# A change to a kernel

A Trainium2 kernel in raw Bass. Each change is traced through the code before it is run; then its result is given, and at the end why.

## The reference

~~~python
import jax, jax.numpy as jnp
from jax import lax
import numpy as np
D_MODEL = 1024
BATCH = 1
SEQ = 512
DEPTH = 1
HEAD_DIM = 64
SB_HEADS = 8
DIL_GROUPS = ((128, 1), (512, 4), (2048, 16))
DIL_KV_HEADS = 4
DIL_Q_HEADS = DIL_KV_HEADS * len(DIL_GROUPS)
D_FF = 2816
ROPE_THETA = 10000.0
RMS_EPS = 1e-6
Q_BLOCK = 128
SB_W = SB_HEADS * HEAD_DIM
DQ_W = DIL_Q_HEADS * HEAD_DIM
DKV_W = DIL_KV_HEADS * HEAD_DIM
IN_SIZES = (SB_W, SB_W, SB_W, DQ_W, DKV_W, DKV_W, 2 * D_MODEL)
IN_WIDTH = SB_W * 3 + DQ_W + 2 * DKV_W + 2 * D_MODEL
kernel_name = "hybrid_stickbreak_dilated_macaron"
def rmsnorm(x, g):
    xf = x.astype(jnp.float32)
    y = xf * lax.rsqrt(jnp.mean(xf * xf, axis=-1, keepdims=True) + RMS_EPS)
    return (y * g.astype(jnp.float32)).astype(x.dtype)
def swiglu(h, w1, w3, w2):
    return (jax.nn.silu(h @ w1) * (h @ w3)) @ w2
def split_heads(t, n):
    b, s, _ = t.shape
    return t.reshape(b, s, n, HEAD_DIM).transpose(0, 2, 1, 3)
def merge_heads(t):
    b, h, s, dh = t.shape
    return t.transpose(0, 2, 1, 3).reshape(b, s, h * dh)
def rope(t):
    s, dh = t.shape[2], t.shape[3]
    half = dh // 2
    inv_freq = ROPE_THETA ** (-jnp.arange(half, dtype=jnp.float32) / half)
    ang = jnp.arange(s, dtype=jnp.float32)[:, None] * inv_freq[None, :]
    cos, sin = jnp.cos(ang), jnp.sin(ang)
    tf = t.astype(jnp.float32)
    t1, t2 = tf[..., :half], tf[..., half:]
    out = jnp.concatenate([t1 * cos - t2 * sin, t2 * cos + t1 * sin], axis=-1)
    return out.astype(t.dtype)
def stick_breaking_attention(q, k, v):
    s_len = q.shape[2]
    scale = HEAD_DIM ** -0.5
    outs = []
    for i in range(s_len // Q_BLOCK):
        t0, end = i * Q_BLOCK, (i + 1) * Q_BLOCK
        qb, kb, vb = q[:, :, t0:end], k[:, :, :end], v[:, :, :end]
        z = jnp.einsum('bhqd,bhkd->bhqk', qb, kb).astype(jnp.float32) * scale
        t_pos = t0 + jnp.arange(Q_BLOCK)[:, None]
        s_pos = jnp.arange(end)[None, :]
        strict = s_pos < t_pos
        log_not = jnp.where(strict, jax.nn.log_sigmoid(-z), 0.0)
        between = lax.cumsum(log_not, axis=3, reverse=True) - log_not
        a = jnp.where(strict, jnp.exp(jax.nn.log_sigmoid(z) + between), 0.0)
        outs.append(jnp.einsum('bhqk,bhkd->bhqd', a.astype(vb.dtype), vb))
    return jnp.concatenate(outs, axis=2)
def dilated_window_attention(q, k, v):
    b, _, s_len, dh = q.shape
    n_groups = len(DIL_GROUPS)
    nb = s_len // Q_BLOCK
    scale = HEAD_DIM ** -0.5
    qg = q.reshape(b, n_groups, DIL_KV_HEADS, nb, Q_BLOCK, dh).transpose(3, 1, 0, 2, 4, 5)
    def block(args):
        qblk, t0 = args
        t_pos = t0 + jnp.arange(Q_BLOCK)
        outs, lses = [], []
        for g, (window, dil) in enumerate(DIL_GROUPS):
            m = jnp.arange(window // dil + 1)
            idx = t_pos[:, None] - dil * m[None, :]
            valid = idx >= 0
            idx = jnp.maximum(idx, 0)
            kg = jnp.take(k, idx, axis=2)
            vg = jnp.take(v, idx, axis=2)
            sc = jnp.einsum('bhqd,bhqmd->bhqm', qblk[g], kg).astype(jnp.float32) * scale
            sc = jnp.where(valid, sc, -jnp.inf)
            mx = jnp.max(sc, axis=-1, keepdims=True)
            e = jnp.exp(sc - mx)
            den = jnp.sum(e, axis=-1, keepdims=True)
            p = e / den
            outs.append(jnp.einsum('bhqm,bhqmd->bhqd', p.astype(vg.dtype), vg).astype(jnp.float32))
            lses.append(mx + jnp.log(den))
        alpha = jax.nn.softmax(jnp.stack(lses), axis=0)
        return jnp.sum(alpha * jnp.stack(outs), axis=0).astype(v.dtype)
    t0s = jnp.arange(nb, dtype=jnp.int32) * Q_BLOCK
    o = lax.map(block, (qg, t0s))
    return o.transpose(1, 2, 0, 3, 4).reshape(b, DIL_KV_HEADS, s_len, dh)
def setup_inputs(seed: int = 0) -> dict:
    key = jax.random.key(seed)
    ks = jax.random.split(key, 20)
    def w(k, shape, fan_in):
        return jax.random.normal(k, shape, jnp.float32) * fan_in ** -0.5
    def gain(k, shape):
        return 1.0 + 0.05 * jax.random.normal(k, shape, jnp.float32)
    L = DEPTH
    return {
        "x": jax.random.normal(ks[0], (BATCH, SEQ, D_MODEL), jnp.float32),
        "g_ffn1": gain(ks[1], (L, D_MODEL)),
        "w1_a": w(ks[2], (L, D_MODEL, D_FF), D_MODEL),
        "w3_a": w(ks[3], (L, D_MODEL, D_FF), D_MODEL),
        "w2_a": w(ks[4], (L, D_FF, D_MODEL), D_FF),
        "g_mix": gain(ks[5], (L, D_MODEL)),
        "w_in": w(ks[6], (L, D_MODEL, IN_WIDTH), D_MODEL),
        "b_gate": 0.01 * jax.random.normal(ks[7], (L, 2 * D_MODEL), jnp.float32),
        "w_sb_out": w(ks[8], (L, SB_W, D_MODEL), SB_W),
        "w_dil_out": w(ks[9], (L, DKV_W, D_MODEL), DKV_W),
        "w_o": w(ks[10], (L, D_MODEL, D_MODEL), D_MODEL),
        "g_ffn2": gain(ks[11], (L, D_MODEL)),
        "w1_b": w(ks[12], (L, D_MODEL, D_FF), D_MODEL),
        "w3_b": w(ks[13], (L, D_MODEL, D_FF), D_MODEL),
        "w2_b": w(ks[14], (L, D_FF, D_MODEL), D_FF),
        "g_final": gain(ks[15], (D_MODEL,)),
    }
def reference(x, g_ffn1, w1_a, w3_a, w2_a, g_mix, w_in, b_gate, w_sb_out, w_dil_out, w_o,
              g_ffn2, w1_b, w3_b, w2_b, g_final):
    split_points = [int(p) for p in np.cumsum(IN_SIZES)[:-1]]
    for l in range(DEPTH):
        h = rmsnorm(x, g_ffn1[l])
        x = x + 0.5 * swiglu(h, w1_a[l], w3_a[l], w2_a[l])
        h = rmsnorm(x, g_mix[l])
        proj = h @ w_in[l]
        q_sb, k_sb, v_sb, q_dl, k_dl, v_dl, gate_pre = jnp.split(proj, split_points, axis=-1)
        gates = jax.nn.sigmoid(gate_pre + b_gate[l])
        g_sb, g_dl = gates[..., :D_MODEL], gates[..., D_MODEL:]
        y_sb = stick_breaking_attention(split_heads(q_sb, SB_HEADS), split_heads(k_sb, SB_HEADS),
                                        split_heads(v_sb, SB_HEADS))
        y_sb = merge_heads(y_sb) @ w_sb_out[l]
        y_dl = dilated_window_attention(rope(split_heads(q_dl, DIL_Q_HEADS)),
                                        rope(split_heads(k_dl, DIL_KV_HEADS)),
                                        split_heads(v_dl, DIL_KV_HEADS))
        y_dl = merge_heads(y_dl) @ w_dil_out[l]
        x = x + (g_sb * y_sb + g_dl * y_dl) @ w_o[l]
        h = rmsnorm(x, g_ffn2[l])
        x = x + 0.5 * swiglu(h, w1_b[l], w3_b[l], w2_b[l])
    return rmsnorm(x, g_final)
_drawn_inputs = setup_inputs
def setup_inputs(seed=0):
    import zlib
    import numpy as np
    out = dict(_drawn_inputs(seed))
    spreads = {}
    factors = {'b_gate': 31.981, 'g_ffn2': 3.006}
    for name, (base, spread) in spreads.items():
        noise = np.random.default_rng([zlib.crc32(name.encode()), seed]).standard_normal(out[name].shape)
        drawn = base * np.exp(spread * noise) if base else spread * noise
        out[name] = __import__('jax').numpy.asarray(drawn.astype(out[name].dtype))
    for name, factor in factors.items():
        out[name] = (out[name] * factor).astype(out[name].dtype)
    return out
~~~

## The kernel

This version passes the check below. Parts that the changes do not touch are left out, as marked.

~~~python
from contextlib import ExitStack
import numpy as np
import concourse.bass as bass
from concourse import mybir
P = 128
SEQ = 512
D = 1024
KD = D // P
FF = 2816
NF = FF // P
CHUNKS = ((0, 8), (8, 8), (16, 6))
HD = 64
SB_PAIRS = 4
DL_PAIRS = 2
NG = 3
DIL = 4
BLK = SEQ // P
EPS = 1e-6
NEG = -1e30
RING = 4
FFN_UNITS = 3 * NF + 2
FFN_A = 0
MIX = 2 * NF + len(CHUNKS) * KD
MIX_UNITS = 3 * SB_PAIRS + (NG + 2) * DL_PAIRS
END = MIX + MIX_UNITS
WO = END + 4 * KD
FFN_B = WO + KD
UNITS = FFN_B + 2 * NF + len(CHUNKS) * KD
END_COLS = ((0, 1024), (1024, 1024), (2048, 512), (2560, 256))
SB_BANKS = (((1, 0), (3, 384)), ((2, 0),), ((0, 0),))
SB_WIDTH = (512, 256, 512)
SB_AT = (0, 512, 768)
def chunk_base(base, c):
    return base + sum(2 * n + KD for _, n in CHUNKS[:c])
def unit_width(u):
    for base in (FFN_A, FFN_B):
        for c, (_, n) in enumerate(CHUNKS):
            at = chunk_base(base, c) + 2 * n
            if at <= u < at + KD:
                return n * P
    if END <= u < WO:
        return END_COLS[(u - END) % 4][1]
    return KD * P
def sb_block(i):
    for b, parts in enumerate(SB_BANKS):
        for blk, col in parts:
            if blk == i:
                return b, col
def mix_schedule():
    sb = lambda hp: [MIX + 3 * hp + n for n in range(3)]
# ... lines 51 to 71 left out
    fill = []
    for n, u in enumerate(dl(1)):
        fill += [[("Ua", u)], [("Ub", u)] + ([("fin", u - 1)] if n else [])]
    fill[-1].append(("fin", dl(1)[-1]))
    for j in range(2 * DL_PAIRS):
        for r in range(DIL):
            s.append(("dscores", (j, r)))
            if r == 1 and j:
                s.append(("dy", j - 1))
            if fill:
                s += fill.pop(0)
            if fill and r % 4 == 0:
                s += fill.pop(0)
            s.append(("dturn", (j, r)))
        s.append(("dpv", j))
    s.append(("dy", 2 * DL_PAIRS - 1))
    return s
MIX_STEPS = mix_schedule()
FINS = [w for kind, w in MIX_STEPS if kind == "fin"]
def mix_kind(u):
    n = u - MIX
    if n < 3 * SB_PAIRS:
        return ("q", "k", "v")[n % 3], n // 3, 0
    n -= 3 * SB_PAIRS
    g = n % (NG + 2)
    return ("rq" if g < NG else ("rk", "rv")[g - NG]), n // (NG + 2), min(g, NG - 1)
ROPES = [u for u in FINS if mix_kind(u)[0] in ("rq", "rk")]
TURNED = [u for u in FINS if mix_kind(u)[0] not in ("q", "k")]
def build(nc, A, out):
    F32, F32R, BF16 = mybir.dt.float32, mybir.dt.float32r, mybir.dt.bfloat16
    ALU, ACT, AX = mybir.AluOpType, mybir.ActivationFunctionType, mybir.AxisListType
    ctx = ExitStack()
    with ctx:
        def sb(name, shape, dt=F32, where=ctx):
            return where.enter_context(nc.sbuf_tensor(name, shape, dt))
        def sem(name):
            return ctx.enter_context(nc.semaphore(name))
# ... lines 109 to 114 left out
        rstd = sb("rstd", [P, SEQ])
        gains = sb("gains", [P, 4, KD])
        bias = sb("bias", [P, 2, KD])
        ones = sb("ones", [P, P])
        cos = sb("cos", [P, SEQ])
        sin = sb("sin", [P, SEQ])
        rot = sb("rot", [P, P])
# ... lines 122 to 131 left out
        rmax = sb("rmax", [P, 2, 4])
        mean, rden, yraw = rope1, rope1, rope2
        with ExitStack() as ffn:
            sq = sb("sq", [P, KD, SEQ], F32, ffn)
            hid_hi = sb("hid_hi", [P, 8, SEQ], F32R, ffn)
            hid_lo = sb("hid_lo", [P, 8, SEQ], F32R, ffn)
            gate = sb("gate", [P, 2, SEQ], F32, ffn)
# ... lines 139 to 142 left out
        with ExitStack() as mix:
            ys_hi = sb("ys_hi", [P, SB_PAIRS, SEQ], F32R, mix)
            ys_lo = sb("ys_lo", [P, SB_PAIRS, SEQ], F32R, mix)
            yd_hi = sb("yd_hi", [P, DL_PAIRS, SEQ], F32R, mix)
            yd_lo = sb("yd_lo", [P, DL_PAIRS, SEQ], F32R, mix)
            with ExitStack() as att:
# ... lines 149 to 159 left out
                def dl_buffers(jp, where):
                    dq_hi[jp] = sb(f"dq_hi{jp}", [P, NG, SEQ], F32R, where)
                    dq_lo[jp] = sb(f"dq_lo{jp}", [P, NG, SEQ], F32R, where)
                    dk_hi[jp] = sb(f"dk_hi{jp}", [P, SEQ], F32R, where)
                    dk_lo[jp] = sb(f"dk_lo{jp}", [P, SEQ], F32R, where)
                    dv_hi[jp] = sb(f"dv_hi{jp}", [P, DIL, 3, HD], F32R, where)
                    dv_lo[jp] = sb(f"dv_lo{jp}", [P, DIL, 3, HD], F32R, where)
                dl_buffers(0, att)
                with ExitStack() as s:
                    sq_hi = sb("sq_hi", [P, 2, SEQ], F32R, s)
                    sq_lo = sb("sq_lo", [P, 2, SEQ], F32R, s)
                    sk_hi = sb("sk_hi", [P, 2, SEQ], F32R, s)
                    sk_lo = sb("sk_lo", [P, 2, SEQ], F32R, s)
                    sv_hi = sb("sv_hi", [P, 2, BLK, P], F32R, s)
                dl_buffers(1, att)
            with ExitStack() as end:
                mg_hi = sb("mg_hi", [P, KD, SEQ], F32R, end)
                mg_lo = sb("mg_lo", [P, KD, SEQ], F32R, end)
                gpre = sb("gpre", [P, 2, SEQ], F32, end)
                gsig = sb("gsig", [P, 2, SEQ], F32, end)
                part = sb("part", [P, 2, SEQ], F32, end)
                merged = sb("merged", [P, 2, SEQ], F32, end)
        acc = [ctx.enter_context(nc.psum_tensor(f"acc{i}", [P, SEQ], F32)) for i in range(RING)]
        bank = [ctx.enter_context(nc.psum_tensor(f"bank{i}", [P, SEQ], F32)) for i in range(4)]
        x_loaded = [sem(f"x_loaded{k}") for k in range(KD)]
        const_loaded = sem("const_loaded")
# ... lines 186 to 188 left out
        unit_done = sem("unit_done")
        acc_read = [sem(f"acc_read{i}") for i in range(RING)]
        consts_made = sem("consts_made")
        sq_done = sem("sq_done")
        xg_hi_done = sem("xg_hi_done")
        xg_lo_done = sem("xg_lo_done")
        sumsq_done = sem("sumsq_done")
        mean_done = sem("mean_done")
        rms_done = sem("rms_done")
        rstd_done = sem("rstd_done")
# ... lines 199 to 206 left out
        op_lo_done = sem("op_lo_done")
# ... lines 208 to 226 left out
        dpv_done = sem("dpv_done")
# ... lines 228 to 230 left out
        gate_done = sem("gate_done")
        merge_step = sem("merge_step")
        mg_hi_done = sem("mg_hi_done")
        mg_lo_done = sem("mg_lo_done")
        y_ready = sem("y_ready")
        out_stored = sem("out_stored")
        N_CONST = 11
        def reads(u0, i):
            n = len([u for u in range(u0 % RING, u0, RING) if not MIX <= u < END])
            return n + i
        block = ctx.enter_context(nc.Block())
        @block.sync
        def _(sp):
            def load(u0, i, src):
                s = u0 % RING
                if u0 >= RING:
                    sp.wait_ge(wlo_done, 4 * i + (u0 - RING + 1))
                sp.dma_start(w_raw[:, s, 0:src.shape[-1]], src).then_inc(w_loaded[s], 16)
            def ffn(base, w13, w2, first):
                for c, (f0, n) in enumerate(CHUNKS):
                    u = chunk_base(base, c)
                    i0 = 0
                    if first and c == 0:
                        i0 = 1
                    if i0 == 1:
                        u += RING
                    with sp.Fori(0, n // 2 - i0) as i:
                        for j in range(4):
                            load(u + j, i, w13[4 * i + (2 * f0 + 4 * i0 + j)])
                    u += 4 * (n // 2 - i0)
                    for m in range(KD):
                        load(u + m, 0, w2[m, :, f0 * P:(f0 + n) * P])
            sp.dma_start(gains[:], A["gains"]).then_inc(const_loaded, 16)
            for k in range(KD):
                sp.dma_start(x[:, k, :], A["xT"][:, k, :]).then_inc(x_loaded[k], 16)
                if k < RING:
# ... lines 267 to 275 left out
            with sp.Fori(0, (MIX_UNITS - 2) // 4) as i:
                for j in range(4):
                    load(MIX + j, i, A["wmix"][4 * i + j])
            for u in range(END - 2, END):
                load(u, 0, A["wmix"][u - MIX])
            with sp.Fori(0, KD) as m:
                for j, (c, n) in enumerate(END_COLS):
                    load(END + j, m, A["wend"][m, :, c:c + n])
            with sp.Fori(0, KD // 4) as i:
                for j in range(4):
                    load(WO + j, i, A["wo"][4 * i + j])
# ... lines 287 to 292 left out
        def _(act):
            def split_hi(u0, i, width):
                s = u0 % RING
                act.wait_ge(w_loaded[s], 16 * i + 16 * (u0 // RING + 1))
                if u0 >= RING:
                    act.wait_ge(unit_done, 4 * i + (u0 - RING + 1))
                act.activation(w_hi[:, s, 0:width], w_raw[:, s, 0:width], ACT.Copy).then_inc(whi_done, 1)
            def square(m, n):
                act.activation(sq[:, m, :], x[:, m, :], ACT.Square).then_inc(sq_done, 1)
            def rms(n):
                act.wait_ge(mean_done, n + 1)
                act.activation(mean[:], mean[:], ACT.Sqrt).then_inc(rms_done, 1)
# ... lines 305 to 312 left out
                    act.activation(act_gate[:, j, :], gate[:, j, :], ACT.Silu).then_inc(silu_done, 1)
                    act.wait_ge(prod_done, 2 * i + (fbase + j + 1))
                    act.activation(hid_hi[:, 2 * i + (j + c), :], prod[:, j, :], ACT.Copy).then_inc(hid_hi_done, 1)
            def ffn(base, fb, n_norm, last):
                for c, (f0, n) in enumerate(CHUNKS):
                    u = chunk_base(base, c)
                    lastpair = 1 if c == len(CHUNKS) - 1 else 0
                    lo = 1 if c == 0 else 0
                    if lo:
                        up_pair(u, fb + f0, 0, 0, True, n_norm)
                    with act.Fori(lo, n // 2 - lastpair) as i:
                        up_pair(u, fb + f0, 0, i, False)
                    if lastpair:
                        i = n // 2 - 1
                        up_pair(u + 4 * i, fb + f0 + 2 * i, 2 * i, 0, True)
                    u += 2 * n
                    for m in range(KD):
                        if u + m + 2 < UNITS:
                            split_hi(u + m + 2, 0, unit_width(u + m + 2))
                        if c == len(CHUNKS) - 1:
                            act.wait_ge(acc_read[(u + m) % RING], reads(u + m, 0) + 1)
                            square(m, 0)
            act.wait_ge(x_loaded[0], 16)
            square(0, 0)
            split_hi(0, 0, KD * P)
            for k in range(1, KD):
                act.wait_ge(x_loaded[k], 16)
                square(k, 0)
                if k == 1:
                    split_hi(1, 0, KD * P)
            ffn(FFN_A, 0, 0, False)
            for kind, w in MIX_STEPS:
                if kind == "Ua":
                    split_hi(w + 2, 0, unit_width(w + 2))
                elif kind == "norm":
                    rms(w)
                elif kind == "fin":
                    what, pair, g = mix_kind(w)
                    n = w - MIX
                    if what in "qk":
# ... lines 353 to 413 left out
                    rows = slice(HD * (w % 2), HD * (w % 2) + HD)
                    act.wait_ge(dy_step, 2 * w + 2)
                    act.activation(yd_hi[rows, w // 2, :], yraw[rows, :], ACT.Copy).then_inc(yd_hi_done, 1)
            with act.Fori(0, KD) as m:
                for j in range(4):
                    v = END + j + 2
                    split_hi(v, m, unit_width(v))
                    if j < 2:
                        act.wait_ge(acc_read[(END + j) % RING], reads(END + j, m) + 1)
                        act.activation(gsig[:, j, :], gpre[:, j, :], ACT.Sigmoid,
                                       bias=bias[:, j, bass.ds(m, 1)]).then_inc(gate_done, 1)
                act.wait_ge(merge_step, 3 * m + 3)
                act.activation(mg_hi[:, m, :], merged[:, 0, :], ACT.Copy).then_inc(mg_hi_done, 1)
            for m in range(KD):
                split_hi(WO + m + 2, 0, KD * P)
                act.wait_ge(acc_read[(WO + m) % RING], reads(WO + m, 0) + 1)
                square(m, 0)
            ffn(FFN_B, NF, 2, True)
            rms(3)
        @block.vector
        def _(dve):
            def split_lo(u0, i, width):
                s = u0 % RING
                dve.wait_ge(whi_done, 4 * i + (u0 + 1))
                if u0 >= RING:
                    dve.wait_ge(unit_done, 4 * i + (u0 - RING + 1))
                dve.tensor_tensor(w_lo[:, s, 0:width], w_raw[:, s, 0:width], w_hi[:, s, 0:width].bitcast(F32),
                                  ALU.subtract).then_inc(wlo_done, 1)
            def prep(m, n):
                g = gains[:, n, m:m + 1]
                dve.tensor_scalar(xg_hi[:, m, :], x[:, m, :], g, None, ALU.mult).then_inc(xg_hi_done, 1)
                dve.wait_ge(xg_hi_done, KD * n + m + 1)
                dve.scalar_tensor_tensor(xg_lo[:, m, :], x[:, m, :], g, xg_hi[:, m, :].bitcast(F32),
                                         ALU.mult, ALU.subtract).then_inc(xg_lo_done, 1)
            def norm(n):
                dve.wait_ge(sumsq_done, n + 1)
                dve.tensor_scalar(mean[:], bank[0][:], 1.0 / D, EPS, ALU.mult, ALU.add).then_inc(mean_done, 1)
                dve.wait_ge(rms_done, n + 1)
                dve.reciprocal(rstd[:], mean[:]).then_inc(rstd_done, 1)
                dve.wait_ge(rstd_done, n + 1)
# ... lines 454 to 470 left out
            def update_x(u, m, scale):
                s = u % RING
                dve.wait_ge(unit_done, u + 1)
                dve.scalar_tensor_tensor(x[:, m, :], acc[s][:], scale, x[:, m, :], ALU.mult,
                                         ALU.add).then_inc(acc_read[s], 1)
                return s, reads(u, 0)
            def ffn(base, fb, n_norm, n_next):
                for c, (f0, n) in enumerate(CHUNKS):
                    u = chunk_base(base, c)
                    lastpair = 1 if c == len(CHUNKS) - 1 else 0
                    lo = 1 if c == 0 else 0
                    if lo:
                        up_pair(u, fb + f0, 0, 0, True, n_norm)
                    with dve.Fori(lo, n // 2 - lastpair) as i:
                        up_pair(u, fb + f0, 0, i, False)
                    if lastpair:
                        i = n // 2 - 1
                        up_pair(u + 4 * i, fb + f0 + 2 * i, 2 * i, 0, True)
                    u += 2 * n
                    for m in range(KD):
                        if u + m + 2 < UNITS:
                            split_lo(u + m + 2, 0, unit_width(u + m + 2))
                        s, before = update_x(u + m, m, 0.5)
                        if c == len(CHUNKS) - 1 and n_next < 3:
                            dve.wait_ge(acc_read[s], before + 1)
                            prep(m, n_next)
            def take_out(w):
                what, pair, g = mix_kind(w)
                if w - 2 >= MIX:
                    dve.wait_ge(op_lo_done, w - 2 - MIX + 1)
                dve.wait_ge(unit_done, w + 1)
                if what == "q":
                    dve.scalar_tensor_tensor(raw[:, w % 2, :], acc[w % RING][:], HD ** -0.5, rstd[:], ALU.mult,
                                             ALU.mult).then_inc(raw_done, 1)
                elif what == "rv":
                    dve.tensor_tensor(raw[:, w % 2, :].rearrange("c (r p) -> c p r", r=DIL),
                                      acc[w % RING][:].rearrange("c (p r) -> c p r", r=DIL),
                                      rstd[:].rearrange("c (p r) -> c p r", r=DIL), ALU.mult).then_inc(raw_done, 1)
                else:
                    dve.tensor_tensor(raw[:, w % 2, :], acc[w % RING][:], rstd[:], ALU.mult).then_inc(raw_done, 1)
            dve.memset(ones[:], 1.0).then_inc(consts_made, 1)
            dve.wait_ge(const_loaded, 16 * N_CONST)
            for k in range(KD):
                dve.wait_ge(x_loaded[k], 16)
                prep(k, 0)
                if k < 2:
                    split_lo(k, 0, KD * P)
            dve.memset(negones[:].bitcast(F32), -1.0).then_inc(consts_made, 1)
            dve.tensor_copy(tri[:], trif).then_inc(consts_made, 1)
            dve.wait_ge(consts_made, 3)
            ffn(FFN_A, 0, 0, 1)
            heads_out = 0
            for kind, w in MIX_STEPS:
                if kind == "Ua":
                    split_lo(w + 2, 0, unit_width(w + 2))
                elif kind == "norm":
                    norm(w)
                    take_out(MIX)
                elif kind == "Ub":
                    if w != MIX:
                        take_out(w)
                elif kind == "fin":
# ... lines 533 to 633 left out
                    dve.wait_ge(yd_hi_done, w + 1)
                    dve.tensor_tensor(yd_lo[rows, w // 2, :], yraw[rows, :], yd_hi[rows, w // 2, :].bitcast(F32),
                                      ALU.subtract).then_inc(yd_done, 1)
            with dve.Fori(0, KD) as m:
                for j in range(4):
                    v = END + j + 2
                    split_lo(v, m, unit_width(v))
                    s = (END + j) % RING
                    dve.wait_ge(unit_done, 4 * m + (END + j + 1))
                    if j < 2:
                        dve.tensor_tensor(gpre[:, j, :], acc[s][:], rstd[:], ALU.mult).then_inc(acc_read[s], 1)
                    else:
                        dve.wait_ge(gate_done, 2 * m + (j - 1))
                        dve.tensor_tensor(part[:, j - 2, :], acc[s][:], gsig[:, j - 2, :], ALU.mult).then_inc(acc_read[s], 1)
                for j in (2, 3):
                    dve.wait_ge(acc_read[(END + j) % RING], reads(END + j, m) + 1)
                dve.tensor_tensor(merged[:, 0, :], part[:, 0, :], part[:, 1, :], ALU.add).then_inc(merge_step, 3)
                dve.wait_ge(merge_step, 3 * m + 3)
                dve.wait_ge(mg_hi_done, m + 1)
                dve.tensor_tensor(mg_lo[:, m, :], merged[:, 0, :], mg_hi[:, m, :].bitcast(F32),
                                  ALU.subtract).then_inc(mg_lo_done, 1)
            for m in range(KD):
                split_lo(WO + m + 2, 0, KD * P)
                s, before = update_x(WO + m, m, 1.0)
                dve.wait_ge(acc_read[s], before + 1)
                prep(m, 2)
            ffn(FFN_B, NF, 2, 3)
            norm(3)
            for m in range(KD):
                dve.scalar_tensor_tensor(x[:, m, :], x[:, m, :], gains[:, 3, m:m + 1], rstd[:], ALU.mult,
                                         ALU.mult).then_inc(y_ready, 1)
        @block.gpsimd
        def _(pool):
            for jp in range(DL_PAIRS):
                if jp == 0:
                    pool.wait_ge(raw_done, 1)
                else:
                    pool.wait_ge(pv_done, 2 * SB_PAIRS)
                pool.memset(dv_hi[jp][:, :, 1, :].bitcast(F32), 1.0).then_inc(dv_ones, 1)
                pool.memset(dv_lo[jp][:, :, 1, :].bitcast(F32), 0.0).then_inc(dv_ones, 1)
        @block.tensor
        def _(pe):
            def product(o, w_h, w_l, r_h, r_l, first, last, check=False):
                pe.matmul(o, w_h, r_h, start=first, stop=False, skip_group_check=check)
                pe.matmul(o, w_h, r_l, start=False, stop=False, skip_group_check=check)
                return pe.matmul(o, w_l, r_h, start=False, stop=last, skip_group_check=check)
            def bank_free(u0, i):
                last = u0 - RING
                if last < 0:
                    return
                if not MIX <= last < END or not isinstance(i, int):
                    pe.wait_ge(acc_read[u0 % RING], reads(u0, i))
                    return
                kind = mix_kind(last)[0]
# ... lines 688 to 693 left out
            def unit(u0, i, rhs, ks, before=None, half=None):
                s = u0 % RING
                n = len(ks)
                lo, hi = {None: (0, n), 0: (0, n // 2), 1: (n // 2, n)}[half]
                if half != 1:
                    pe.wait_ge(wlo_done, 4 * i + (u0 + 1))
                    bank_free(u0, i)
                for k in range(lo, hi):
                    if before:
                        before(k)
                    r_h, r_l = rhs(ks[k])
                    mm = product(acc[s][:], w_hi[:, s, k * P:(k + 1) * P], w_lo[:, s, k * P:(k + 1) * P], r_h, r_l,
                                 k == 0, k == n - 1)
                if half != 0:
                    mm.then_inc(unit_done, 1)
            xg = lambda k: (xg_hi[:, k, :], xg_lo[:, k, :])
            hid = lambda k: (hid_hi[:, k, :], hid_lo[:, k, :])
            K8 = list(range(KD))
            def norm(n):
                for k in range(KD):
                    pe.wait_ge(sq_done, KD * n + k + 1)
                    mm = pe.matmul(bank[0][:], ones[:], sq[:, k, :], start=(k == 0), stop=(k == KD - 1))
                mm.then_inc(sumsq_done, 1)
            def ffn(base, fb, n_norm):
                for c, (f0, n) in enumerate(CHUNKS):
                    u = chunk_base(base, c)
                    lo = 0
                    if c == 0:
                        lo = 1
                        unit(u, 0, xg, K8, lambda k: pe.wait_ge(xg_lo_done, KD * n_norm + k + 1))
                        norm(n_norm)
                        for j in (1, 2, 3):
                            unit(u + j, 0, xg, K8)
                    with pe.Fori(lo, n // 2) as i:
                        for j in range(4):
                            unit(u + j, i, xg, K8)
                    u += 2 * n
                    ks = list(range(n))
                    for m in range(4):
                        unit(u + m, 0, hid, ks, (lambda k: pe.wait_ge(hid_lo_done, fb + f0 + k + 1)) if m == 0 else None)
                    for m in range(4, 8):
                        unit(u + m, 0, hid, ks)
# ... lines 736 to 841 left out
                                     pT_hi[:, b, :], pT_lo[:, b, :], b == 0, b == DIL - 1)
                    mm.then_inc(dpv_done, 1)
            pe.wait_ge(yd_done, 2 * DL_PAIRS)
            pe.wait_ge(op_lo_done, MIX_UNITS)
            with pe.Fori(0, KD) as m:
                unit(END, m, xg, K8)
                unit(END + 1, m, xg, K8)
                unit(END + 2, m, lambda k: (ys_hi[:, k, :], ys_lo[:, k, :]), list(range(SB_PAIRS)))
                unit(END + 3, m, lambda k: (yd_hi[:, k, :], yd_lo[:, k, :]), list(range(DL_PAIRS)))
            for m in range(KD):
                unit(WO + m, 0, lambda k: (mg_hi[:, k, :], mg_lo[:, k, :]), K8,
                     (lambda k: pe.wait_ge(mg_lo_done, k + 1)) if m == 0 else None)
# ... lines 854 to 856 left out
    half = HD // 2
# ... lines 858 to 871 left out
    def bf16_bits(v):
        return (np.asarray(v, np.float32).view(np.uint32) >> 16).astype(np.uint16)
# ... lines 874 to 884 left out
def kernel(**inputs):
# ... lines 886 to 888 left out
    def units(w):
        k, m = w.shape
        return w.reshape(k // P, P, m // P, P).transpose(2, 1, 0, 3).reshape(m // P, P, k)
    def pairs(w1, w3):
        return np.stack([units(w1), units(w3)], 1).reshape(2 * NF, P, D)
    win = units(a["w_in"][0])
    SBT, DQT = SB_PAIRS, NG * DL_PAIRS
    order = []
# ... lines 897 to 899 left out
    for jp in range(DL_PAIRS):
        order += [dq + DL_PAIRS * g + jp for g in range(NG)] + [dk + jp, dk + DL_PAIRS + jp]
    gate0 = dk + 2 * DL_PAIRS
    wend = np.concatenate([win[gate0:gate0 + KD], win[gate0 + KD:gate0 + 2 * KD], units(a["w_sb_out"][0]),
                           units(a["w_dil_out"][0])], 2)
    cols = lambda v: v.reshape(-1, P).T
    arrays = {
        "xT": a["x"][0].T.reshape(KD, P, SEQ).transpose(1, 0, 2),
        "gains": np.stack([cols(a[n].reshape(-1)) for n in ("g_ffn1", "g_mix", "g_ffn2", "g_final")], 1),
        "bias": cols(a["b_gate"][0]).reshape(P, 2, KD),
        "w13a": pairs(a["w1_a"][0], a["w3_a"][0]), "w2a": units(a["w2_a"][0]),
        "w13b": pairs(a["w1_b"][0], a["w3_b"][0]), "w2b": units(a["w2_b"][0]),
        "wmix": win[order], "wend": wend, "wo": units(a["w_o"][0]),
    }
    arrays.update(constants())
    arrays = {k: np.ascontiguousarray(v) for k, v in arrays.items()}
    nc = bacc.Bacc("TRN2", target_bir_lowering=False, num_devices=1)
    A = {n: nc.dram_tensor("in_" + n, v.shape, mybir.dt.from_np(v.dtype), kind="ExternalInput").ap()
         for n, v in arrays.items()}
    out = nc.dram_tensor("out", (P, KD, SEQ), mybir.dt.float32, kind="ExternalOutput").ap()
# ... lines 920 to 924 left out
~~~

## The check

Each version is built for the chip and then run in the instruction-level simulator with its race detector on. The run must end, and the outputs must be finite and agree with the reference within bounds. A version can fail by a data race, a semaphore race, a deadlock, NaN or inf, wrong values, a read of memory that it has not written, or a refusal by the build. The simulator fills memory that was never written with NaN and refuses most reads of bytes that still belong to an earlier tile.

## Change 1, to the kernel above

~~~diff
--- before.py
+++ after.py
@@ -22,11 +22,12 @@
 FFN_A = 0
 MIX = 2 * NF + len(CHUNKS) * KD
 MIX_UNITS = 3 * SB_PAIRS + (NG + 2) * DL_PAIRS
-END = MIX + MIX_UNITS
-WO = END + 4 * KD
+GATE = MIX + MIX_UNITS
+END = GATE + KD
+WO = END + 3 * KD
 FFN_B = WO + KD
 UNITS = FFN_B + 2 * NF + len(CHUNKS) * KD
-END_COLS = ((0, 1024), (1024, 1024), (2048, 512), (2560, 256))
+END_COLS = ((0, 1024), (1024, 512), (1536, 256))
 SB_BANKS = (((1, 0), (3, 384)), ((2, 0),), ((0, 0),))
 SB_WIDTH = (512, 256, 512)
 SB_AT = (0, 512, 768)
@@ -39,7 +40,7 @@
             if at <= u < at + KD:
                 return n * P
     if END <= u < WO:
-        return END_COLS[(u - END) % 4][1]
+        return END_COLS[(u - END) % 3][1]
     return KD * P
 def sb_block(i):
     for b, parts in enumerate(SB_BANKS):
@@ -73,15 +74,16 @@
     for n, u in enumerate(dl(1)):
         fill += [[("Ua", u)], [("Ub", u)] + ([("fin", u - 1)] if n else [])]
     fill[-1].append(("fin", dl(1)[-1]))
+    gates = [[(half, u)] for u in range(GATE, END) for half in ("Ua", "Ub")]
     for j in range(2 * DL_PAIRS):
         for r in range(DIL):
             s.append(("dscores", (j, r)))
             if r == 1 and j:
                 s.append(("dy", j - 1))
-            if fill:
-                s += fill.pop(0)
-            if fill and r % 4 == 0:
-                s += fill.pop(0)
+            src = fill if j < 2 else gates
+            for _ in range(2 if j >= 2 or r % 4 == 0 else 1):
+                if src:
+                    s += src.pop(0)
             s.append(("dturn", (j, r)))
         s.append(("dpv", j))
     s.append(("dy", 2 * DL_PAIRS - 1))
@@ -115,6 +117,7 @@
         rstd = sb("rstd", [P, SEQ])
         gains = sb("gains", [P, 4, KD])
         bias = sb("bias", [P, 2, KD])
+        hbias = sb("hbias", [P, 2, KD])
         ones = sb("ones", [P, P])
         cos = sb("cos", [P, SEQ])
         sin = sb("sin", [P, SEQ])
@@ -132,7 +135,8 @@
         rmax = sb("rmax", [P, 2, 4])
         mean, rden, yraw = rope1, rope1, rope2
         with ExitStack() as ffn:
-            sq = sb("sq", [P, KD, SEQ], F32, ffn)
+            ssum = sb("ssum", [P, SEQ], F32, ffn)
+            sq = sb("sq", [P, 2, SEQ], F32, ffn)
             hid_hi = sb("hid_hi", [P, 8, SEQ], F32R, ffn)
             hid_lo = sb("hid_lo", [P, 8, SEQ], F32R, ffn)
             gate = sb("gate", [P, 2, SEQ], F32, ffn)
@@ -164,7 +168,6 @@
                     dk_lo[jp] = sb(f"dk_lo{jp}", [P, SEQ], F32R, where)
                     dv_hi[jp] = sb(f"dv_hi{jp}", [P, DIL, 3, HD], F32R, where)
                     dv_lo[jp] = sb(f"dv_lo{jp}", [P, DIL, 3, HD], F32R, where)
-                dl_buffers(0, att)
                 with ExitStack() as s:
                     sq_hi = sb("sq_hi", [P, 2, SEQ], F32R, s)
                     sq_lo = sb("sq_lo", [P, 2, SEQ], F32R, s)
@@ -172,13 +175,14 @@
                     sk_lo = sb("sk_lo", [P, 2, SEQ], F32R, s)
                     sv_hi = sb("sv_hi", [P, 2, BLK, P], F32R, s)
                 dl_buffers(1, att)
+                with ExitStack() as s:
+                    dl_buffers(0, s)
+                gsb = sb("gsb", [P, KD, SEQ], F32, att)
             with ExitStack() as end:
                 mg_hi = sb("mg_hi", [P, KD, SEQ], F32R, end)
                 mg_lo = sb("mg_lo", [P, KD, SEQ], F32R, end)
-                gpre = sb("gpre", [P, 2, SEQ], F32, end)
-                gsig = sb("gsig", [P, 2, SEQ], F32, end)
+                gdl = sb("gdl", [P, 2, SEQ], F32, end)
                 part = sb("part", [P, 2, SEQ], F32, end)
-                merged = sb("merged", [P, 2, SEQ], F32, end)
         acc = [ctx.enter_context(nc.psum_tensor(f"acc{i}", [P, SEQ], F32)) for i in range(RING)]
         bank = [ctx.enter_context(nc.psum_tensor(f"bank{i}", [P, SEQ], F32)) for i in range(4)]
         x_loaded = [sem(f"x_loaded{k}") for k in range(KD)]
@@ -192,6 +196,9 @@
         sq_done = sem("sq_done")
         xg_hi_done = sem("xg_hi_done")
         xg_lo_done = sem("xg_lo_done")
+        sum_done = sem("sum_done")
+        gains_loaded = sem("gains_loaded")
+        hbias_made = sem("hbias_made")
         sumsq_done = sem("sumsq_done")
         mean_done = sem("mean_done")
         rms_done = sem("rms_done")
@@ -234,9 +241,9 @@
         mg_lo_done = sem("mg_lo_done")
         y_ready = sem("y_ready")
         out_stored = sem("out_stored")
-        N_CONST = 11
+        N_CONST = 10
         def reads(u0, i):
-            n = len([u for u in range(u0 % RING, u0, RING) if not MIX <= u < END])
+            n = len([u for u in range(u0 % RING, u0, RING) if not MIX <= u < GATE])
             return n + i
         block = ctx.enter_context(nc.Block())
         @block.sync
@@ -260,7 +267,7 @@
                     u += 4 * (n // 2 - i0)
                     for m in range(KD):
                         load(u + m, 0, w2[m, :, f0 * P:(f0 + n) * P])
-            sp.dma_start(gains[:], A["gains"]).then_inc(const_loaded, 16)
+            sp.dma_start(gains[:], A["gains"]).then_inc(gains_loaded, 16)
             for k in range(KD):
                 sp.dma_start(x[:, k, :], A["xT"][:, k, :]).then_inc(x_loaded[k], 16)
                 if k < RING:
@@ -276,11 +283,15 @@
             with sp.Fori(0, (MIX_UNITS - 2) // 4) as i:
                 for j in range(4):
                     load(MIX + j, i, A["wmix"][4 * i + j])
-            for u in range(END - 2, END):
+            for u in range(GATE - 2, GATE):
                 load(u, 0, A["wmix"][u - MIX])
-            with sp.Fori(0, KD) as m:
-                for j, (c, n) in enumerate(END_COLS):
-                    load(END + j, m, A["wend"][m, :, c:c + n])
+            with sp.Fori(0, KD // 4) as i:
+                for j in range(4):
+                    load(GATE + j, i, A["wgate"][4 * i + j])
+            with sp.Fori(0, KD // 4) as i:
+                for j in range(12):
+                    c, n = END_COLS[j % 3]
+                    load(END + j, 3 * i, A["wend"][4 * i + j // 3, :, c:c + n])
             with sp.Fori(0, KD // 4) as i:
                 for j in range(4):
                     load(WO + j, i, A["wo"][4 * i + j])
@@ -298,7 +309,10 @@
                     act.wait_ge(unit_done, 4 * i + (u0 - RING + 1))
                 act.activation(w_hi[:, s, 0:width], w_raw[:, s, 0:width], ACT.Copy).then_inc(whi_done, 1)
             def square(m, n):
-                act.activation(sq[:, m, :], x[:, m, :], ACT.Square).then_inc(sq_done, 1)
+                if m >= 3:
+                    act.wait_ge(sum_done, (KD - 1) * n + m - 2)
+                dst = sq[:, m % 2, :] if m else ssum[:]
+                act.activation(dst, x[:, m, :], ACT.Square).then_inc(sq_done, 1)
             def rms(n):
                 act.wait_ge(mean_done, n + 1)
                 act.activation(mean[:], mean[:], ACT.Sqrt).then_inc(rms_done, 1)
@@ -313,7 +327,7 @@
                     act.activation(act_gate[:, j, :], gate[:, j, :], ACT.Silu).then_inc(silu_done, 1)
                     act.wait_ge(prod_done, 2 * i + (fbase + j + 1))
                     act.activation(hid_hi[:, 2 * i + (j + c), :], prod[:, j, :], ACT.Copy).then_inc(hid_hi_done, 1)
-            def ffn(base, fb, n_norm, last):
+            def ffn(base, fb, n_norm, n_next):
                 for c, (f0, n) in enumerate(CHUNKS):
                     u = chunk_base(base, c)
                     lastpair = 1 if c == len(CHUNKS) - 1 else 0
@@ -331,21 +345,26 @@
                             split_hi(u + m + 2, 0, unit_width(u + m + 2))
                         if c == len(CHUNKS) - 1:
                             act.wait_ge(acc_read[(u + m) % RING], reads(u + m, 0) + 1)
-                            square(m, 0)
-            act.wait_ge(x_loaded[0], 16)
-            square(0, 0)
+                            square(m, n_next)
             split_hi(0, 0, KD * P)
-            for k in range(1, KD):
+            for k in range(KD):
                 act.wait_ge(x_loaded[k], 16)
                 square(k, 0)
-                if k == 1:
+                if k == 3:
                     split_hi(1, 0, KD * P)
-            ffn(FFN_A, 0, 0, False)
+            act.preload_act_table_set("silu_and_others")
+            ffn(FFN_A, 0, 0, 1)
             for kind, w in MIX_STEPS:
                 if kind == "Ua":
                     split_hi(w + 2, 0, unit_width(w + 2))
                 elif kind == "norm":
                     rms(w)
+                    act.preload_act_table_set("natural_log_exp_and_others")
+                elif kind == "Ub" and w >= GATE:
+                    act.wait_ge(acc_read[w % RING], reads(w, 0) + 1)
+                    act.wait_ge(hbias_made, 1)
+                    act.activation(gsb[:, w - GATE, :], gsb[:, w - GATE, :], ACT.Tanh, scale=0.5,
+                                   bias=hbias[:, 0, w - GATE:w - GATE + 1]).then_inc(gate_done, 1)
                 elif kind == "fin":
                     what, pair, g = mix_kind(w)
                     n = w - MIX
@@ -414,21 +433,24 @@
                     rows = slice(HD * (w % 2), HD * (w % 2) + HD)
                     act.wait_ge(dy_step, 2 * w + 2)
                     act.activation(yd_hi[rows, w // 2, :], yraw[rows, :], ACT.Copy).then_inc(yd_hi_done, 1)
-            with act.Fori(0, KD) as m:
-                for j in range(4):
+            with act.Fori(0, KD // 4) as i:
+                for j in range(12):
                     v = END + j + 2
-                    split_hi(v, m, unit_width(v))
-                    if j < 2:
-                        act.wait_ge(acc_read[(END + j) % RING], reads(END + j, m) + 1)
-                        act.activation(gsig[:, j, :], gpre[:, j, :], ACT.Sigmoid,
-                                       bias=bias[:, j, bass.ds(m, 1)]).then_inc(gate_done, 1)
-                act.wait_ge(merge_step, 3 * m + 3)
-                act.activation(mg_hi[:, m, :], merged[:, 0, :], ACT.Copy).then_inc(mg_hi_done, 1)
+                    split_hi(v, 3 * i, unit_width(v))
+                    m = 4 * i + j // 3
+                    if j % 3 == 0:
+                        act.wait_ge(acc_read[(END + j) % RING], reads(END + j, 3 * i) + 1)
+                        act.activation(gdl[:, j // 3 % 2, :], gdl[:, j // 3 % 2, :], ACT.Tanh, scale=0.5,
+                                       bias=hbias[:, 1, bass.ds(m, 1)]).then_inc(gate_done, 1)
+                    if j % 3 == 2:
+                        act.wait_ge(merge_step, m + 1)
+                        act.activation(mg_hi[:, m, :], part[:, 0, :], ACT.Copy, scale=0.5).then_inc(mg_hi_done, 1)
             for m in range(KD):
                 split_hi(WO + m + 2, 0, KD * P)
                 act.wait_ge(acc_read[(WO + m) % RING], reads(WO + m, 0) + 1)
-                square(m, 0)
-            ffn(FFN_B, NF, 2, True)
+                square(m, 2)
+            act.preload_act_table_set("silu_and_others")
+            ffn(FFN_B, NF, 2, 3)
             rms(3)
         @block.vector
         def _(dve):
@@ -445,6 +467,12 @@
                 dve.wait_ge(xg_hi_done, KD * n + m + 1)
                 dve.scalar_tensor_tensor(xg_lo[:, m, :], x[:, m, :], g, xg_hi[:, m, :].bitcast(F32),
                                          ALU.mult, ALU.subtract).then_inc(xg_lo_done, 1)
+            def add_square(m, n):
+                if m:
+                    dve.wait_ge(sq_done, KD * n + m + 1)
+                    if m > 1:
+                        dve.wait_ge(sum_done, (KD - 1) * n + m - 1)
+                    dve.tensor_tensor(ssum[:], ssum[:], sq[:, m % 2, :], ALU.add).then_inc(sum_done, 1)
             def norm(n):
                 dve.wait_ge(sumsq_done, n + 1)
                 dve.tensor_scalar(mean[:], bank[0][:], 1.0 / D, EPS, ALU.mult, ALU.add).then_inc(mean_done, 1)
@@ -491,9 +519,11 @@
                         if u + m + 2 < UNITS:
                             split_lo(u + m + 2, 0, unit_width(u + m + 2))
                         s, before = update_x(u + m, m, 0.5)
-                        if c == len(CHUNKS) - 1 and n_next < 3:
-                            dve.wait_ge(acc_read[s], before + 1)
-                            prep(m, n_next)
+                        if c == len(CHUNKS) - 1:
+                            if n_next < 3:
+                                dve.wait_ge(acc_read[s], before + 1)
+                                prep(m, n_next)
+                            add_square(m, n_next)
             def take_out(w):
                 what, pair, g = mix_kind(w)
                 if w - 2 >= MIX:
@@ -509,12 +539,16 @@
                 else:
                     dve.tensor_tensor(raw[:, w % 2, :], acc[w % RING][:], rstd[:], ALU.mult).then_inc(raw_done, 1)
             dve.memset(ones[:], 1.0).then_inc(consts_made, 1)
-            dve.wait_ge(const_loaded, 16 * N_CONST)
+            dve.wait_ge(gains_loaded, 16)
+            split_lo(0, 0, KD * P)
             for k in range(KD):
                 dve.wait_ge(x_loaded[k], 16)
                 prep(k, 0)
-                if k < 2:
-                    split_lo(k, 0, KD * P)
+                add_square(k, 0)
+                if k == 3:
+                    split_lo(1, 0, KD * P)
+            dve.wait_ge(const_loaded, 16 * N_CONST)
+            dve.tensor_scalar(hbias[:], bias[:], 0.5, None, ALU.mult).then_inc(hbias_made, 1)
             dve.memset(negones[:].bitcast(F32), -1.0).then_inc(consts_made, 1)
             dve.tensor_copy(tri[:], trif).then_inc(consts_made, 1)
             dve.wait_ge(consts_made, 3)
@@ -526,6 +560,11 @@
                 elif kind == "norm":
                     norm(w)
                     take_out(MIX)
+                elif kind == "Ub" and w >= GATE:
+                    dve.wait_ge(unit_done, w + 1)
+                    dve.wait_ge(dpv_done, 2)
+                    dve.tensor_tensor(gsb[:, w - GATE, :], acc[w % RING][:], rstd[:],
+                                      ALU.mult).then_inc(acc_read[w % RING], 1)
                 elif kind == "Ub":
                     if w != MIX:
                         take_out(w)
@@ -634,29 +673,37 @@
                     dve.wait_ge(yd_hi_done, w + 1)
                     dve.tensor_tensor(yd_lo[rows, w // 2, :], yraw[rows, :], yd_hi[rows, w // 2, :].bitcast(F32),
                                       ALU.subtract).then_inc(yd_done, 1)
-            with dve.Fori(0, KD) as m:
-                for j in range(4):
-                    v = END + j + 2
-                    split_lo(v, m, unit_width(v))
-                    s = (END + j) % RING
-                    dve.wait_ge(unit_done, 4 * m + (END + j + 1))
-                    if j < 2:
-                        dve.tensor_tensor(gpre[:, j, :], acc[s][:], rstd[:], ALU.mult).then_inc(acc_read[s], 1)
+            with dve.Fori(0, KD // 4) as i:
+                for j in range(12):
+                    u, v = END + j, END + j + 2
+                    s = u % RING
+                    m = 4 * i + j // 3
+                    split_lo(v, 3 * i, unit_width(v))
+                    dve.wait_ge(unit_done, 12 * i + (u + 1))
+                    if j % 3 == 0:
+                        dve.tensor_tensor(gdl[:, j // 3 % 2, :], acc[s][:], rstd[:], ALU.mult).then_inc(acc_read[s], 1)
+                    elif j % 3 == 1:
+                        if j == 1:
+                            dve.wait_ge(mg_lo_done, 4 * i)
+                        dve.scalar_tensor_tensor(part[:, 0, :], gsb[:, m, :], 1.0, acc[s][:], ALU.add,
+                                                 ALU.mult).then_inc(acc_read[s], 1)
                     else:
-                        dve.wait_ge(gate_done, 2 * m + (j - 1))
-                        dve.tensor_tensor(part[:, j - 2, :], acc[s][:], gsig[:, j - 2, :], ALU.mult).then_inc(acc_read[s], 1)
-                for j in (2, 3):
-                    dve.wait_ge(acc_read[(END + j) % RING], reads(END + j, m) + 1)
-                dve.tensor_tensor(merged[:, 0, :], part[:, 0, :], part[:, 1, :], ALU.add).then_inc(merge_step, 3)
-                dve.wait_ge(merge_step, 3 * m + 3)
-                dve.wait_ge(mg_hi_done, m + 1)
-                dve.tensor_tensor(mg_lo[:, m, :], merged[:, 0, :], mg_hi[:, m, :].bitcast(F32),
-                                  ALU.subtract).then_inc(mg_lo_done, 1)
+                        dve.wait_ge(gate_done, m + (KD + 1))
+                        dve.scalar_tensor_tensor(part[:, 1, :], gdl[:, j // 3 % 2, :], 1.0, acc[s][:], ALU.add,
+                                                 ALU.mult).then_inc(acc_read[s], 1)
+                        dve.wait_ge(acc_read[s], reads(u, 3 * i) + 1)
+                        dve.wait_ge(acc_read[(u - 1) % RING], reads(u - 1, 3 * i) + 1)
+                        dve.tensor_tensor(part[:, 0, :], part[:, 0, :], part[:, 1, :], ALU.add).then_inc(merge_step, 1)
+                        dve.wait_ge(merge_step, m + 1)
+                        dve.wait_ge(mg_hi_done, m + 1)
+                        dve.scalar_tensor_tensor(mg_lo[:, m, :], part[:, 0, :], 0.5, mg_hi[:, m, :].bitcast(F32),
+                                                 ALU.mult, ALU.subtract).then_inc(mg_lo_done, 1)
             for m in range(KD):
                 split_lo(WO + m + 2, 0, KD * P)
                 s, before = update_x(WO + m, m, 1.0)
                 dve.wait_ge(acc_read[s], before + 1)
                 prep(m, 2)
+                add_square(m, 2)
             ffn(FFN_B, NF, 2, 3)
             norm(3)
             for m in range(KD):
@@ -681,7 +728,7 @@
                 last = u0 - RING
                 if last < 0:
                     return
-                if not MIX <= last < END or not isinstance(i, int):
+                if not MIX <= last < GATE:
                     pe.wait_ge(acc_read[u0 % RING], reads(u0, i))
                     return
                 kind = mix_kind(last)[0]
@@ -710,10 +757,8 @@
             hid = lambda k: (hid_hi[:, k, :], hid_lo[:, k, :])
             K8 = list(range(KD))
             def norm(n):
-                for k in range(KD):
-                    pe.wait_ge(sq_done, KD * n + k + 1)
-                    mm = pe.matmul(bank[0][:], ones[:], sq[:, k, :], start=(k == 0), stop=(k == KD - 1))
-                mm.then_inc(sumsq_done, 1)
+                pe.wait_ge(sum_done, (KD - 1) * (n + 1))
+                pe.matmul(bank[0][:], ones[:], ssum[:], start=True, stop=True).then_inc(sumsq_done, 1)
             def ffn(base, fb, n_norm):
                 for c, (f0, n) in enumerate(CHUNKS):
                     u = chunk_base(base, c)
@@ -842,12 +887,13 @@
                                      pT_hi[:, b, :], pT_lo[:, b, :], b == 0, b == DIL - 1)
                     mm.then_inc(dpv_done, 1)
             pe.wait_ge(yd_done, 2 * DL_PAIRS)
-            pe.wait_ge(op_lo_done, MIX_UNITS)
-            with pe.Fori(0, KD) as m:
-                unit(END, m, xg, K8)
-                unit(END + 1, m, xg, K8)
-                unit(END + 2, m, lambda k: (ys_hi[:, k, :], ys_lo[:, k, :]), list(range(SB_PAIRS)))
-                unit(END + 3, m, lambda k: (yd_hi[:, k, :], yd_lo[:, k, :]), list(range(DL_PAIRS)))
+            ys = lambda k: (ys_hi[:, k, :], ys_lo[:, k, :])
+            yd = lambda k: (yd_hi[:, k, :], yd_lo[:, k, :])
+            with pe.Fori(0, KD // 4) as i:
+                for j in range(0, 12, 3):
+                    unit(END + j, 3 * i, xg, K8)
+                    unit(END + j + 1, 3 * i, ys, K8[0:SB_PAIRS])
+                    unit(END + j + 2, 3 * i, yd, K8[0:DL_PAIRS])
             for m in range(KD):
                 unit(WO + m, 0, lambda k: (mg_hi[:, k, :], mg_lo[:, k, :]), K8,
                      (lambda k: pe.wait_ge(mg_lo_done, k + 1)) if m == 0 else None)
@@ -900,7 +946,7 @@
     for jp in range(DL_PAIRS):
         order += [dq + DL_PAIRS * g + jp for g in range(NG)] + [dk + jp, dk + DL_PAIRS + jp]
     gate0 = dk + 2 * DL_PAIRS
-    wend = np.concatenate([win[gate0:gate0 + KD], win[gate0 + KD:gate0 + 2 * KD], units(a["w_sb_out"][0]),
+    wend = np.concatenate([win[gate0 + KD:gate0 + 2 * KD], units(a["w_sb_out"][0]),
                            units(a["w_dil_out"][0])], 2)
     cols = lambda v: v.reshape(-1, P).T
     arrays = {
@@ -909,7 +955,7 @@
         "bias": cols(a["b_gate"][0]).reshape(P, 2, KD),
         "w13a": pairs(a["w1_a"][0], a["w3_a"][0]), "w2a": units(a["w2_a"][0]),
         "w13b": pairs(a["w1_b"][0], a["w3_b"][0]), "w2b": units(a["w2_b"][0]),
-        "wmix": win[order], "wend": wend, "wo": units(a["w_o"][0]),
+        "wmix": win[order], "wgate": win[gate0:gate0 + KD], "wend": wend, "wo": units(a["w_o"][0]),
     }
     arrays.update(constants())
     arrays = {k: np.ascontiguousarray(v) for k, v in arrays.items()}
~~~

### Trace

1. Hunks in order.
- Constants: GATE splits eight units out of END. END_COLS drops to three entries, and `unit_width` uses `% 3`.
- `mix_schedule`: gate entries join the steps for j >= 2.
- SBUF: `hbias` and `ssum` are new, `sq` shrinks to two slots, `dl_buffers(0)` moves after `dl_buffers(1)`, `gsb` lies over it, and `gdl` replaces `gpre`/`gsig`/`merged`.
- Semaphores: `sum_done`, `gains_loaded`, `hbias_made`; N_CONST goes to 10; `reads` excludes only MIX..GATE.
- SP: `wgate` loads, and `wend` in 2 trips of 12 units.
- ACT: ping-pong squares, Tanh gates, table preloads, END loop of 2 x 12.
- DVE: `add_square`, gate take-out, `hbias`, END loop of 2 x 12.
- PE: `bank_free` condition, single-matmul norm, END loop; the `op_lo_done` wait is removed.
- Host: `wend` narrows, `wgate` is added.

2. Numbering. MIX = 44 + 24 = 68 and MIX_UNITS = 12 + 10 = 22, so GATE = 90, END = 98, WO = 98 + 24 = 122, FFN_B = 130. WO is unchanged. The new `wend` row is 1024 + 512 + 256 = 1792 columns, which END_COLS covers.

3. SP loads. The mix loop runs 5 trips of 4 (68..87), then 88 and 89, then `wgate` 90..97. `load(END + j, 3 * i, ...)` waits `wlo_done` at 12i + u0 - 3, and two trips give 98..121. Source row `4 * i + j // 3` runs 0..3, then 4..7. WO + 1 = 123 is loaded with all 1024 columns. The load side agrees with the units.

4. Square sums. `square(m, n)` with m >= 3 waits `sum_done` 7n + m - 2. For n = 0, m = 3 this is 1, the add of m = 1 that frees `sq[:, 1]`. For m = 7 it is 5, the add of m = 5. `add_square` waits `sq_done` 8n + m + 1, and norm waits 7(n + 1). The sequence uses n = 0, 1, 2, 3: start, end of FFN_A, WO loop, end of FFN_B. Could startup block? ACT issues `split_hi(0, ...)` first and DVE takes `split_lo(0, ...)` before the x loop. At k = 3 ACT needs the sum of m = 1, which DVE reaches before asking for unit 1. No cycle.

5. Does `ssum` collide with `ys_hi`? Mix writes follow `rstd` of norm 1, hence after the matmul that reads `ssum`. At n = 2, `square(0, 2)` follows WO's `acc_read`, so the PE reads of `ys` are done. Ordered both ways.

6. Gate schedule. There are 16 half entries, and j = 2, 3 offer 2 x 4 x 2 = 16 places, so all are issued. Ua of 90 splits 92, and Ua of 97 splits 99 = END + 1, so the END loop must split from END + 2 onwards. `bank_free` for 90..93 enters the partly unseen branch with last = 86..89; that body is not guessed at.

7. `gsb` against `dl_buffers(0)`. `gsb` is 8 x 2 KiB = 16 KiB. The old set starts with dq_hi 6, dq_lo 6, dk_hi 2 and dk_lo 2 KiB, exactly 16. DVE writes after `dve.wait_ge(dpv_done, 2)`; if each head increments once, heads 0 and 1 are finished. Part of the pv code is left out, but the printed increment sits at the end of a head's matmul group.

8. Is `gsb` overwritten by the `end` buffers? They take 16 + 16 + 4 + 4 = 40 KiB from the start of `att`. `gsb` starts 22 KiB past the buffers declared in lines 149 to 159, so those must hold at least 18 KiB. The sizes are left out; this stays open and is not counted as a fault.

9. Gate arithmetic. sigmoid(z + b) = 0.5(1 + tanh(0.5z + 0.5b)), with `hbias` = 0.5b. `part[:, 0]` becomes (1 + t1)y1 + (1 + t2)y2; both `mg_hi` and `mg_lo` apply 0.5. Algebra correct. `gate_done` is 8 after the gates, and DVE waits m + 9 before using `gdl`. `gsb` is read without that wait at m = 0, but DVE has waited for the last `yd_hi_done`, an ACT instruction behind every gate Tanh. The Trainium skill's PSUM page calls the ScalarE queue strict FIFO and says engine-attached updates fire on completion, so that increment follows the Tanh.

10. `acc_read` in END. Twelve units per trip put three in each slot, so `reads(u, 3 * i) + 1` names the current read. `gdl` alternates on j // 3 % 2; its previous user at m - 2 has been consumed behind `merge_step`. `part[:, 1]` is rewritten only after `merge_step` m + 1. Counts hold.

11. Widths in the END loop. Both ACT and DVE use v = END + j + 2 with `unit_width(v)`, a Python constant fixed per j and shared by both trips.
- Trip 0, j = 0: v = 100, 2 % 3 = 2, width 256, unit 100 is the yd unit. Right.
- Trip 0, j = 10: v = 110, 12 % 3 = 0, width 1024. Right.
- Trip 0, j = 11: v = 111, 13 % 3 = 1, width 512, a ys unit. Right.
- Trip 1, j = 9: real unit 121, 11 % 3 = 2, width 256. Right.
- Trip 1, j = 10: real unit 122 = WO, width 1024. Right.
- Trip 1, j = 11: real unit 123 = WO + 1, width still 512, while the unit needs KD * P = 1024.

12. Does anything else split the rest of WO + 1? The following loops start at `split_hi(WO + m + 2, 0, KD * P)` and `split_lo(WO + m + 2, 0, KD * P)`, that is unit 124. Nothing covers columns 512..1023 of slot 123 % 4 = 3. In the old code j = 2, 3 gave v = END + 4, END + 5 with % 4 equal to 0 and 1, both 1024 wide, so the crossing into WO was harmless there.

13. What PE reads. `unit(WO + m, 0, ..., K8)` at m = 1 uses `w_hi[:, 3, k * P:(k + 1) * P]` for k = 0..7. For k = 4..7 the bytes come from the last wide occupant of slot 3: unit 119 = END + 21, 21 % 3 = 0, a 1024-wide dilated-gate weight unit. They are written and finite, in `w_hi` and `w_lo` alike, and ordered by earlier semaphores. So neither NaN nor a race results. Half of the contraction for output block 1 of `w_o` uses gate weights of the same scale as the right ones.

14. Effect. `update_x(WO + 1, 1, 1.0)` adds a wrong sum to `x[:, 1, :]`, comparable in size to the true mixer contribution. It feeds the third norm, FFN_B with `g_ffn2` about 3, and the output. The error far exceeds rounding, on every schedule.

15. Remaining places. The ACT table preload affects only which set is active. `scalar_tensor_tensor` takes one PSUM tensor (`acc`) beside one SBUF tensor, which the PSUM page permits for VectorE. The removed `op_lo_done` wait is covered by the gate units having taken the mix banks.

16. Weighing. The certain fault is the 512-column split of WO + 1, giving finite wrong values. The open items (`end` against `gsb`, the unseen `bank_free` body) are only possible. The forecast is that the run ends and the comparison fails.

Verdict before the run: it gives wrong values (chance of passing: 4 in 100).

### Result

The version gave wrong values.

~~~text
output 0 (1, 512, 1024): relative error 1.588e-01 (under 2e-2 is asked for); farthest at (0, 10, 130): -1.655370831489563 for -0.6571594476699829
~~~

## Trying a fix

Step 11 found it: unit 123, WO + 1, gets a 512-column split. The message's error 1.588e-01 against 2e-2 fits, and column 130 lies in block 1, which that unit updates. The repair can supply the wider of each `j`'s two widths, one per trip, in both `split_hi` and `split_lo`.

~~~diff
--- before.py
+++ after.py
@@ -437,5 +437,5 @@
                 for j in range(12):
                     v = END + j + 2
-                    split_hi(v, 3 * i, unit_width(v))
+                    split_hi(v, 3 * i, max(unit_width(v), unit_width(v + 12)))
                     m = 4 * i + j // 3
                     if j % 3 == 0:
@@ -679,5 +679,5 @@
                     s = u % RING
                     m = 4 * i + j // 3
-                    split_lo(v, 3 * i, unit_width(v))
+                    split_lo(v, 3 * i, max(unit_width(v), unit_width(v + 12)))
                     dve.wait_ge(unit_done, 12 * i + (u + 1))
                     if j % 3 == 0:
~~~

Only j = 11 changes, to 1024 columns, so unit 123 is split whole. In trip 0 unit 111 is also split whole; its extra `w_raw` columns still hold unit 107's loaded data, and the slot waits cover the whole slot, so neither NaN nor a race should arise. PE reads only 512 columns of unit 111. Counts and space stay unchanged. A hidden overlap of `gsb` with the `end` buffers remains a small risk. Chance of passing: 93 in 100.

The patched version passed the check.

The pass confirms the width repair in the simulator; the patched version was not run on a chip. The patch cures the fault: in the second trip unit 123 is now split over all 1024 columns. It gives up a tight width: in the first trip both engines also split 512 columns of unit 111 that PE does not read. The pass also shows no failure from the `gsb` overlap left open. The printed lines show no other place to mend.

## Why change 1 failed

The rule comes from the code: a width that Python computes while the kernel is built cannot follow a runtime trip, so one width per `j` must suit each real unit it stands for. Before the change, the prefetch past the loop's end wrapped onto the two gate entries, whose width equals that of a `wo` unit. A chip would be harmed too (not run), since the instructions themselves name too few columns.

The trace in hindsight. The forecast was right. Step 11 decided it by pairing the built widths at the end of the second trip with the real units they stand for; steps 12 and 13 showed that nothing else splits the missing columns and named what stood in them. Steps 6 and 8 left open the `bank_free` body and the sizes before `gsb`; the patched version keeps both, which settles them for the check. Step 7 leaned on partly unseen pv code. Step 15 guessed at the table preload and at how the removed `op_lo_done` wait is covered; both stand in the patched version. Step 10 did not test the reuse of `part[:, 0]` against the sparse `mg_lo_done` wait; the patched version keeps that wait and passes. No second fault showed.

To carry over. When a runtime loop is built with Python-chosen widths and prefetches units ahead, compute the width for the real unit in every trip, above all in the last, where the prefetch crosses into the next phase. The built width must be at least the widest of them, and the extra columns it reads in the other trips must be written and free to use. A period change from 4 to 3 can turn a harmless crossing into a short one.
